# Neighbourhood attention (group B): the scale moved onto the queries, the column mask folded into the bias table on the host, and the on-chip table preparation removed

A Trainium2 kernel in raw Bass, reviewed for correctness before it was run.

## The reference

~~~python
import math
import jax
import jax.numpy as jnp
from jax import lax
import numpy as np
D_MODEL = 1024
BATCH = 1
SEQ = 512
DEPTH = 2
GROUP_WIDTH = D_MODEL // 4
HEAD_DIM = 64
N_HEADS_A = GROUP_WIDTH // HEAD_DIM
DIFF_DH = HEAD_DIM // 2
N_HEADS_B = GROUP_WIDTH // HEAD_DIM
CONV_CH = GROUP_WIDTH
CONV_GROUPS = 4
CONV_K = 31
N_HEADS_D = GROUP_WIDTH // HEAD_DIM
DILATED_CFG = ((128, 1), (512, 4), (2048, 16))
GRID_W = 64
NA_KH_MAX = 8
NA_KW = 16
ROPE_THETA = 10000.0
Q_BLOCK = 128
N_GROUPS = 4
EXPERTS_PER_GROUP = 8
N_EXPERTS = N_GROUPS * EXPERTS_PER_GROUP
TOP_K_INNER = 2
D_EXPERT = D_MODEL // 2
MOE_BLOCK = 256
EPS = 1e-6
NEG_INF = -1e30
W_A = 3 * N_HEADS_A * HEAD_DIM
W_B = 3 * N_HEADS_B * HEAD_DIM
W_C = 2 * CONV_CH
W_D = 3 * N_HEADS_D * HEAD_DIM
P_IN = W_A + W_B + W_C + W_D
kernel_name = "hybrid_parallel_mixer_hmoe_block"
F32 = jnp.float32
def rms_norm(x, g):
    xf = x.astype(F32)
    y = xf * lax.rsqrt(jnp.mean(xf * xf, axis=-1, keepdims=True) + EPS)
    return (y * g.astype(F32)).astype(x.dtype)
def rotary(x):
    s, d = x.shape[1], x.shape[-1]
    inv = ROPE_THETA ** (-jnp.arange(0, d, 2, dtype=F32) / d)
    ang = jnp.arange(s, dtype=F32)[:, None] * inv[None, :]
    shp = (1, s) + (1,) * (x.ndim - 3) + (d // 2,)
    cos, sin = jnp.cos(ang).reshape(shp), jnp.sin(ang).reshape(shp)
    xf = x.astype(F32)
    x1, x2 = xf[..., : d // 2], xf[..., d // 2:]
    return jnp.concatenate([x1 * cos - x2 * sin, x2 * cos + x1 * sin], axis=-1).astype(x.dtype)
def diff_attention(q, k, v, lam_params, subln_g, layer_idx):
    b, s, h = q.shape[:3]
    lam_init = 0.8 - 0.6 * math.exp(-0.3 * layer_idx)
    lp = lam_params.astype(F32)
    lam = jnp.exp(jnp.sum(lp[0] * lp[1])) - jnp.exp(jnp.sum(lp[2] * lp[3])) + lam_init
    q, k = rotary(q), rotary(k)
    scale = DIFF_DH ** -0.5
    nqb = s // Q_BLOCK
    qb = jnp.moveaxis(q.reshape(b, nqb, Q_BLOCK, h, 2, DIFF_DH), 1, 0)
    def block(qi):
        sc = jnp.einsum('bqhce,bkhce->bhcqk', qi, k).astype(F32) * scale
        p = jax.nn.softmax(sc, axis=-1)
        a = p[:, :, 0] - lam * p[:, :, 1]
        return jnp.einsum('bhqk,bkhe->bqhe', a.astype(v.dtype), v)
    o = jnp.moveaxis(lax.map(block, qb), 0, 1).reshape(b, s, h, 2 * DIFF_DH)
    o = rms_norm(o, subln_g) * (1.0 - lam_init)
    return o.reshape(b, s, h * 2 * DIFF_DH)
def neighborhood_attention(q, k, v, rpb):
    b, s, h, e = q.shape
    rows = s // GRID_W
    kh = min(NA_KH_MAX, rows)
    kw = NA_KW
    qg = q.reshape(b, rows, GRID_W, h, e)
    kg = k.reshape(b, rows, GRID_W, h, e)
    vg = v.reshape(b, rows, GRID_W, h, e)
    ri = jnp.arange(rows)
    ci = jnp.arange(GRID_W)
    row_start = jnp.clip(ri - kh // 2, 0, rows - kh)
    row_idx = row_start[:, None] + jnp.arange(kh)[None, :]
    col_start = jnp.clip(ci - kw // 2, 0, GRID_W - kw)
    col_ok = (ci[None, :] >= col_start[:, None]) & (ci[None, :] < col_start[:, None] + kw)
    kr = kg[:, row_idx]
    vr = vg[:, row_idx]
    dr = row_idx - ri[:, None] + NA_KH_MAX - 1
    dc = jnp.clip(ci[None, :] - ci[:, None], -(kw - 1), kw - 1) + kw - 1
    bias = rpb.astype(F32)[:, dr[:, None, :, None], dc[None, :, None, :]]
    sc = jnp.einsum('bijhe,biawhe->bhijaw', qg, kr).astype(F32) * (e ** -0.5) + bias[None]
    sc = jnp.where(col_ok[:, None, :], sc, NEG_INF)
    p = jax.nn.softmax(sc.reshape(b, h, rows, GRID_W, kh * GRID_W), axis=-1).reshape(sc.shape)
    o = jnp.einsum('bhijaw,biawhe->bijhe', p.astype(v.dtype), vr)
    return o.reshape(b, s, h * e)
def conformer_conv(u, w_dw, b_dw, g_n, b_n):
    a, g = jnp.split(u, 2, axis=-1)
    z = a * jax.nn.sigmoid(g)
    z = lax.conv_general_dilated(
        z, w_dw[:, None, :].astype(z.dtype), window_strides=(1,),
        padding=[(CONV_K // 2, CONV_K // 2)], dimension_numbers=('NWC', 'WIO', 'NWC'),
        feature_group_count=CONV_CH) + b_dw.astype(z.dtype)
    b, s, ch = z.shape
    zf = z.astype(F32).reshape(b, s, CONV_GROUPS, ch // CONV_GROUPS)
    mu = jnp.mean(zf, axis=-1, keepdims=True)
    var = jnp.mean(jnp.square(zf - mu), axis=-1, keepdims=True)
    zn = ((zf - mu) * lax.rsqrt(var + EPS)).reshape(b, s, ch) * g_n.astype(F32) + b_n.astype(F32)
    return jax.nn.silu(zn).astype(u.dtype)
def dilated_branch(q, k, v, dilation, n_side):
    b, s, h, e = q.shape
    L = s // dilation
    blk = n_side
    nb = -(-L // blk)
    Lp = nb * blk
    def split(t):
        return t.reshape(b, L, dilation, h, e).transpose(0, 2, 1, 3, 4).reshape(b * dilation, L, h, e)
    qs, ks, vs = split(q), split(k), split(v)
    qb = jnp.pad(qs, ((0, 0), (0, Lp - L), (0, 0), (0, 0))).reshape(-1, nb, blk, h, e)
    def band(t):
        tp = jnp.pad(t, ((0, 0), (blk, Lp - L + blk), (0, 0), (0, 0))).reshape(-1, nb + 2, blk, h, e)
        return jnp.concatenate([tp[:, :-2], tp[:, 1:-1], tp[:, 2:]], axis=2)
    kb, vb = band(ks), band(vs)
    qpos = jnp.arange(nb)[:, None] * blk + jnp.arange(blk)[None, :]
    kpos = jnp.arange(nb)[:, None] * blk - blk + jnp.arange(3 * blk)[None, :]
    rel = kpos[:, None, :] - qpos[:, :, None]
    ok = (jnp.abs(rel) <= n_side) & (kpos[:, None, :] >= 0) & (kpos[:, None, :] < L)
    sc = jnp.einsum('ncqhe,nckhe->nhcqk', qb, kb).astype(F32) * (e ** -0.5)
    sc = jnp.where(ok, sc, NEG_INF)
    m = jnp.max(sc, axis=-1, keepdims=True)
    pe = jnp.exp(sc - m)
    l = jnp.sum(pe, axis=-1, keepdims=True)
    o = jnp.einsum('nhcqk,nckhe->ncqhe', (pe / l).astype(v.dtype), vb)
    lse = (m + jnp.log(l))[..., 0]
    def merge(t):
        t = t.reshape((b, dilation, Lp) + t.shape[2:])[:, :, :L]
        t = jnp.swapaxes(t, 1, 2)
        return t.reshape((b, s) + t.shape[3:])
    o = merge(o.reshape(b * dilation, Lp, h, e))
    lse = merge(jnp.transpose(lse, (0, 2, 3, 1)).reshape(b * dilation, Lp, h))
    return o, lse
def dilated_attention(q, k, v):
    b, s, h, e = q.shape
    q, k = rotary(q), rotary(k)
    outs, lses = [], []
    for window, dil in DILATED_CFG:
        o, lse = dilated_branch(q, k, v, dil, window // (2 * dil))
        outs.append(o)
        lses.append(lse)
    wts = jax.nn.softmax(jnp.stack(lses, axis=0), axis=0)
    o = jnp.einsum('gbsh,gbshe->bshe', wts, jnp.stack(outs, axis=0).astype(F32))
    return o.astype(v.dtype).reshape(b, s, h * e)
def expert_dispatch(xt, eid, gates, w_gate, w_up, w_down):
    T, d = xt.shape
    A = T * TOP_K_INNER
    flat_e = eid.reshape(-1)
    flat_tok = jnp.repeat(jnp.arange(T), TOP_K_INNER, total_repeat_length=A)
    flat_g = gates.reshape(-1)
    order = jnp.argsort(flat_e)
    se, stok, sg = flat_e[order], flat_tok[order], flat_g[order]
    counts = jnp.bincount(flat_e, length=N_EXPERTS)
    seg_start = jnp.cumsum(counts) - counts
    padded = (counts + MOE_BLOCK - 1) // MOE_BLOCK * MOE_BLOCK
    pad_end = jnp.cumsum(padded)
    pad_start = pad_end - padded
    dest = pad_start[se] + jnp.arange(A) - seg_start[se]
    nblk = A // MOE_BLOCK + N_EXPERTS
    buf_tok = jnp.zeros((nblk * MOE_BLOCK,), jnp.int32).at[dest].set(stok.astype(jnp.int32))
    blk_e = jnp.minimum(jnp.searchsorted(pad_end, jnp.arange(nblk) * MOE_BLOCK, side='right'), N_EXPERTS - 1)
    xb = xt[buf_tok].reshape(nblk, MOE_BLOCK, d)
    def run(args):
        xe, e_i = args
        hdn = jax.nn.silu(xe @ w_gate[e_i]) * (xe @ w_up[e_i])
        return hdn @ w_down[e_i]
    yb = lax.map(run, (xb, blk_e)).reshape(nblk * MOE_BLOCK, d)
    contrib = yb[dest].astype(F32) * sg[:, None]
    return jnp.zeros((T, d), F32).at[stok].add(contrib).astype(xt.dtype)
def hier_moe(h, w_rg, w_re, w_gate, w_up, w_down):
    b, s, d = h.shape
    xt = h.reshape(-1, d)
    lg = (xt @ w_rg).astype(F32)
    pg = jax.nn.softmax(lg, axis=-1)
    grp = jnp.argmax(lg, axis=-1)
    p_grp = jnp.take_along_axis(pg, grp[:, None], axis=-1)
    le = jnp.einsum('td,gde->tge', xt, w_re).astype(F32)
    le = jnp.take_along_axis(le, grp[:, None, None], axis=1)[:, 0]
    top_v, top_i = lax.top_k(le, TOP_K_INNER)
    gates = p_grp * jax.nn.softmax(top_v, axis=-1)
    eid = grp[:, None] * EXPERTS_PER_GROUP + top_i
    return expert_dispatch(xt, eid, gates, w_gate, w_up, w_down).reshape(b, s, d)
def setup_inputs(seed: int = 0) -> dict:
    key = jax.random.key(seed)
    ks = jax.random.split(key, 24)
    L, D = DEPTH, D_MODEL
    nrm = lambda k, shp, sc: jax.random.normal(k, shp, F32) * sc
    return {
        "x": nrm(ks[0], (BATCH, SEQ, D), 1.0),
        "c": nrm(ks[1], (BATCH, D), 1.0),
        "w_ada": nrm(ks[2], (L, D, 6 * D), 0.5 * D ** -0.5),
        "b_ada": nrm(ks[3], (L, 6 * D), 0.01),
        "g_norm1": 1.0 + nrm(ks[4], (L, D), 0.05),
        "g_norm2": 1.0 + nrm(ks[5], (L, D), 0.05),
        "w_in": nrm(ks[6], (L, D, P_IN), D ** -0.5),
        "diff_lambda": nrm(ks[7], (L, 4, DIFF_DH), 0.1),
        "diff_subln": 1.0 + nrm(ks[8], (L, 2 * DIFF_DH), 0.05),
        "na_rpb": nrm(ks[9], (L, N_HEADS_B, 2 * NA_KH_MAX - 1, 2 * NA_KW - 1), 0.05),
        "conv_dw": nrm(ks[10], (L, CONV_K, CONV_CH), CONV_K ** -0.5),
        "conv_b": nrm(ks[11], (L, CONV_CH), 0.01),
        "conv_norm_g": 1.0 + nrm(ks[12], (L, CONV_CH), 0.05),
        "conv_norm_b": nrm(ks[13], (L, CONV_CH), 0.01),
        "w_out": nrm(ks[14], (L, D, D), D ** -0.5),
        "w_router_group": nrm(ks[15], (L, D, N_GROUPS), D ** -0.5),
        "w_router_expert": nrm(ks[16], (L, N_GROUPS, D, EXPERTS_PER_GROUP), D ** -0.5),
        "w_exp_gate": nrm(ks[17], (L, N_EXPERTS, D, D_EXPERT), D ** -0.5),
        "w_exp_up": nrm(ks[18], (L, N_EXPERTS, D, D_EXPERT), D ** -0.5),
        "w_exp_down": nrm(ks[19], (L, N_EXPERTS, D_EXPERT, D), D_EXPERT ** -0.5),
        "g_final": 1.0 + nrm(ks[20], (D,), 0.05),
    }
def reference(x, c, w_ada, b_ada, g_norm1, g_norm2, w_in, diff_lambda, diff_subln, na_rpb,
              conv_dw, conv_b, conv_norm_g, conv_norm_b, w_out, w_router_group, w_router_expert,
              w_exp_gate, w_exp_up, w_exp_down, g_final):
    b, s, d = x.shape
    ca = jax.nn.silu(c)
    for l in range(DEPTH):
        mod = ca @ w_ada[l] + b_ada[l]
        sh1, sc1, gt1, sh2, sc2, gt2 = [m[:, None, :] for m in jnp.split(mod, 6, axis=-1)]
        h = rms_norm(x, g_norm1[l]) * (1.0 + sc1) + sh1
        proj = h @ w_in[l]
        pa, pb, pc, pd = jnp.split(proj, [W_A, W_A + W_B, W_A + W_B + W_C], axis=-1)
        qa, ka, va = jnp.split(pa, 3, axis=-1)
        ya = diff_attention(qa.reshape(b, s, N_HEADS_A, 2, DIFF_DH),
                            ka.reshape(b, s, N_HEADS_A, 2, DIFF_DH),
                            va.reshape(b, s, N_HEADS_A, HEAD_DIM),
                            diff_lambda[l], diff_subln[l], l)
        qb_, kb_, vb_ = [t.reshape(b, s, N_HEADS_B, HEAD_DIM) for t in jnp.split(pb, 3, axis=-1)]
        yb = neighborhood_attention(qb_, kb_, vb_, na_rpb[l])
        yc = conformer_conv(pc, conv_dw[l], conv_b[l], conv_norm_g[l], conv_norm_b[l])
        qd, kd, vd = [t.reshape(b, s, N_HEADS_D, HEAD_DIM) for t in jnp.split(pd, 3, axis=-1)]
        yd = dilated_attention(qd, kd, vd)
        mix = jnp.concatenate([ya, yb, yc, yd], axis=-1) @ w_out[l]
        x = x + gt1 * mix
        h2 = rms_norm(x, g_norm2[l]) * (1.0 + sc2) + sh2
        x = x + gt2 * hier_moe(h2, w_router_group[l], w_router_expert[l],
                               w_exp_gate[l], w_exp_up[l], w_exp_down[l])
    return rms_norm(x, g_final)
_drawn_inputs = setup_inputs
def setup_inputs(seed=0):
    import zlib
    import numpy as np
    out = dict(_drawn_inputs(seed))
    spreads = {}
    factors = {'b_ada': 3.309,
     'g_norm1': 3.564,
     'diff_lambda': 6.464,
     'diff_subln': 4.313,
     'na_rpb': 8.0,
     'conv_b': 8.0,
     'conv_norm_g': 5.059,
     'conv_norm_b': 24.344}
    for name, (base, spread) in spreads.items():
        noise = np.random.default_rng([zlib.crc32(name.encode()), seed]).standard_normal(out[name].shape)
        drawn = base * np.exp(spread * noise) if base else spread * noise
        out[name] = jnp.asarray(drawn.astype(out[name].dtype))
    for name, factor in factors.items():
        out[name] = (out[name] * factor).astype(out[name].dtype)
    return out
~~~

## The kernel before

This version passed the check below.

Parts that the change does not touch are left out, as marked.

~~~python
import itertools
from contextlib import ExitStack
import concourse.bass as bass
from concourse import mybir
ALU = mybir.AluOpType
ACT = mybir.ActivationFunctionType
AX_X = mybir.AxisListType.X
F32 = mybir.dt.float32
I32 = mybir.dt.int32
U32 = mybir.dt.uint32
P = 128
D, S, DEPTH = 1024, 512, 2
TT = S // P
KD = D // P
NMOD = 6
GW = D // 4
HD = 64
DIFF = HD // 2
NH = GW // HD
P_IN = 3 * GW * 3 + 2 * GW
TAPS = 31
HALO = TAPS // 2
GRID_W, GRID_H, NA_W = 64, S // 64, 16
RPB_H, RPB_W = 15, 31
NG, EPG = 4, 8
NE = NG * EPG
DE = D // 2
KE = DE // P
NLOG = NG + NE
EPS = 1e-6
NEG = -1e30
HALF = P // 2
CAP = P
NBLK = S // CAP
SLOTS = 6
UNITS_ADA = NMOD * D // 512
WIN_COLS = [(8 * GW, 512), (6 * GW, 512), (10 * GW, 256), (0, 512), (2 * GW, 256), (3 * GW, 512), (5 * GW, 256)]
ADA_STEPS = [1, 9, 12, 29]
NORM1_UNITS = 4
GROUPS = "DAB"
FIRST_F = {"A": 0, "B": 2, "C": 4, "D": 6}
NO_SLOT = 4096
SUBLN_INIT = [0.8 - 0.6 * 2.718281828459045 ** (-0.3 * i) for i in range(DEPTH)]
CONSTS = {"ident": 128, "before": 128, "groupmean": 128, "ones": 1, "iota": P, "ids": 2 * TT, "bit": NE, "first": NG,
          "fold32": 32, "cosA": TT * DIFF, "sinA": TT * DIFF, "cosD": TT * HD, "sinD": TT * HD, "colmask": GRID_W, "eps": 1}
C_AT, _n = {}, 0
for _k, _w in CONSTS.items():
    C_AT[_k] = _n
    _n += _w
NCONST = _n
UNITS = [(g, hp, t, h) for g in GROUPS for hp in range(2) for t in range(TT) for h in (range(2) if g == "A" else [None])]
NU = len(UNITS)
FIRST_U = {g: min(u for u in range(NU) if UNITS[u][0] == g) for g in GROUPS}
LAST_U = {g: max(u for u in range(NU) if UNITS[u][0] == g) for g in GROUPS}
PAIR_OF = [2 * TT * GROUPS.index(g) + TT * hp + t for g, hp, t, h in UNITS]
NPAIR = PAIR_OF[-1] + 1
LAG = {"D": 2, "A": 3, "B": 2}
TURN_STEP = [u + LAG[UNITS[u][0]] for u in range(NU)]
NSTEP = NU + LAG["B"] + 1
NPROB = 4
MEAN_STEP = NU + 1
MOD_LAG = 2
K_EARLY, K_B, K_A = [4, 5, 6, 7], [2, 3], [0, 1]
K_OUT = K_EARLY + K_B + K_A
TAPS_FIRST, TAPS_QK = 16, 5
NSMALL = 2 * TAPS + 7
# ... lines 67 to 70 left out
BOTH_CLOSE = TURN_STEP[LAST_U["A"]] + 1
# ... lines 72 to 77 left out
NMAXIMA, NEXPS = maxima_before(NU), exps_before(NU)
ADA_EARLY = [[(l, u) for u in range(NORM1_UNITS, UNITS_ADA) if u // 2 % 3 == 2] for l in range(DEPTH)]
ADA_LATER = [[(l, u) for u in range(NORM1_UNITS, UNITS_ADA) if u // 2 % 3 != 2] for l in range(DEPTH)]
WIN_FIRST = 4
ADA_NEXT = [[(l + 1, u) for u in range(NORM1_UNITS) if l + 1 < DEPTH] for l in range(DEPTH)]
# ... lines 83 to 95 left out
ORDER = unit_order()
UNIT = {key: n for n, key in enumerate(ORDER)}
HOME, FEATURES, WORK, PIECES = SLOTS, SLOTS + 1, SLOTS + 2, SLOTS + 3
NBUF = SLOTS + 4
NEXP = 3 * NE
TURN = NBUF
LAST_PIECES = 3
ATT = [[n for n, key in enumerate(ORDER) if key[0] != "exp" and key[1] in ((l,) if l else (0, 1)) and (n < UNIT["exp", 0, 0]) == (l == 0)]
# ... lines 104 to 120 left out
RING, BUF = plan_buffers()
# ... lines 122 to 137 left out
NMAP = 2 * NU
def view(t, offset, dims):
    return bass.AP(t.tensor if isinstance(t, bass.AP) else t, offset, dims)
def plan_banks():
    used, at = [0] * 8, {}
    turn = {"mm": 0, "tr": 0, "o": 0, "xT": 0, "x2": 0}
    rings = {"mm": [0, 1, 2], "tr": [4, 5], "o": [6], "xT": [3, 4, 5, 6], "x2": [4, 5, 6]}
    def take(key, where):
        if isinstance(where, str):
            b = rings[where][turn[where] % len(rings[where])]
# ... lines 148 to 225 left out
def program(nc, a):
    bank_of = plan_banks()
    ctx = ExitStack()
    with ctx:
        def sb(name, shape, dt=F32):
            return ctx.enter_context(nc.sbuf_tensor(name, shape, dt))
        def sem(name):
            return ctx.enter_context(nc.semaphore(name))
        def dram(name, shape, dt=F32):
            return nc.dram_tensor(name, shape, dt, kind="Internal").ap()
        xn2_d = [dram(f"xn2_d{l}", (S, D)) for l in range(DEPTH)]
        yexp_d = [dram(f"yexp_d{l}", (2 * S, D)) for l in range(DEPTH)]
        ps = ctx.enter_context(nc.psum_tensor("ps", [P, 8, 512], F32))
# ... lines 239 to 257 left out
        masks = sb("masks", [P, 2, S])
        bias_t = [qkT[g].rearrange("p f s -> p (f s)") for g in "DA"]
        probs = work[:, 0:NPROB * S].rearrange("p (i s) -> p i s", i=NPROB)
        prob = [probs[:, i, :] for i in range(NPROB)]
# ... lines 262 to 270 left out
        early_sum = [arena[:, 4096 + 512 * i:4096 + 512 * i + 512] for i in range(4)]
        cst = sb("cst", [P, NCONST])
        C = {k: cst[:, C_AT[k]:C_AT[k] + w] for k, w in CONSTS.items()}
        ca = sb("ca", [P, KD])
        csil = sb("csil", [P, KD])
        ones = view(cst, C_AT["ones"], [[NCONST, P], [0, P]])
        modb = sb("modb", [P, DEPTH * NMOD, KD])
        gcol = sb("gcol", [P, 2, DEPTH, KD])
        modc = sb("modc", [P, 4, KD])
        lamrow = probT[0][:, 0, :]
        lam = probT[0][:, 1, 0:2 * DIFF]
        neglam = sb("neglam", [P, 4])
        small = sb("small", [P, NSMALL])
# ... lines 284 to 320 left out
        weight_rows = [[place[:, 512 * i:512 * i + 512] for i in range(KD)] for place in places] \
            + [[piece[:, i:i + 512] for part in pieces for at, piece in part for i in range(0, piece.shape[1], 512)]]
        gfin = [(0, cst[:, C_AT["cosA"]:C_AT["cosA"] + 768]), (768, rT[:, :, :].rearrange("p i q -> p (i q)"))]
        dil = masks[:, :, :].rearrange("p a s -> p (a s)")[:, 0:2 * S - P]
        list_parts = prob[3][:, 0:P]
# ... lines 326 to 334 left out
        drained = [sem(f"bank_drained{b}") for b in range(8)]
        consts_in, x_in = sem("consts_in"), sem("x_in")
        params_in = sem("params_in")
        table_in = sem("table_in")
        silu_ready = sem("silu_ready")
        dve_chain, pool_chain = sem("dve_chain"), sem("pool_chain")
        ada_in = sem("ada_in")
        mod_ready = sem("mod_ready")
        early_ready = sem("early_sum_ready")
        sq_summed = sem("sq_summed")
        sq_ready = sem("sq_ready")
        sqA_ready = sem("sqA_ready")
        rinv_ready, rT_ready = sem("rinv_ready"), sem("rT_ready")
        xs_ready = sem("xs_ready")
        halo_ready = sem("halo_ready")
        sig_ready = sem("sig_ready")
        rot_ready = sem("rot_ready")
        max_ready = sem("max_ready")
        exp_ready = sem("exp_ready")
        mix_ready = sem("mix_ready")
        yA_ready = sem("yA_ready")
        bias_in, bias_ready = sem("bias_in"), sem("bias_ready")
        conv_done = [sem(f"conv_done{f}") for f in range(2)]
        stat_ready = sem("stat_ready")
        norm_ready = sem("norm_ready")
        conv_ready, conv_silu = sem("conv_ready"), sem("conv_silu")
        mixed, mixed_last = sem("mixed"), sem("mixed_last")
        router_ready = sem("router_ready")
        xn_out = sem("xn_out")
        rin_ready, rexp_ready = sem("rin_ready"), sem("rexp_ready")
        hots_ready = sem("hots_ready")
        slots_ready = sem("slots_ready")
        gidx_ready, more_ready = sem("gidx_ready"), sem("more_ready")
        xg_in = [sem(f"xg_in{j}") for j in range(2)]
        yrow_out = [sem(f"yrow_out{j}") for j in range(2)]
        lower_in = [sem(f"lower_rows_in{t}") for t in range(TT)]
        yrow_in = [sem(f"upper_rows_in{t}") for t in range(TT)]
        over_ready = sem("over_ready")
        over_w = [sem(f"over_weights{l}") for l in range(DEPTH)]
        over_xg = [sem(f"over_tokens{l}") for l in range(DEPTH)]
        over_pe = [sem(f"over_pe{l}") for l in range(DEPTH)]
        over_act = [sem(f"over_act{l}") for l in range(DEPTH)]
        over_dve = [sem(f"over_dve{l}") for l in range(DEPTH)]
# ... lines 378 to 382 left out
        N_PARAMS, N_TABLES = 4, 2
        def bank(key):
            return ps[:, bank_of[key][0], :]
        def bank4(key):
            return bank(key).rearrange("p (a s) -> p a s", a=4)
        def fills(ins, key):
            ins.then_inc(filled[bank_of[key][0]], 1)
        def drains(ins, key):
            ins.then_inc(drained[bank_of[key][0]], 1)
        def await_filled(eng, key):
# ... lines 393 to 402 left out
        def last_use(unit):
# ... lines 404 to 410 left out
            return (l, "out", TT - 1, u) if kind == "wout" else None
        def unit_probs(u):
            k = u % 2 if u < FIRST_U["A"] else (u - FIRST_U["A"]) % 3
            return (late_probs[:, 0, :], late_probs[:, 1, :]) if k == 2 else (prob[2 * k], prob[2 * k + 1])
        def await_unit_probs(eng, l, u):
            if u < 2:
                await_filled(eng, (l, "qkT", "B", TT - 1))
            elif u == FIRST_U["A"] + 2:
                await_filled(eng, (l, "o", PAIR_OF[LAST_U["D"]]))
# ... lines 420 to 440 left out
        NQK = len(GROUPS) * TT
        def prob_of(n):
            return prob[n % NPROB]
        def await_prob(eng, l, n):
            n -= NPROB
            if n >= 0:
                await_filled(eng, (l, "qkT", GROUPS[n // TT], n % TT))
        def expert_bank(l, b):
            return bank_of[(l, "exp", b)][1]
        HE = NE // 2
        def route(dve, link, ada_turned, mod_out, l):
# ... lines 452 to 463 left out
            W = 2 * (S + 2 * HALO)
# ... lines 465 to 640 left out
        def _(sp):
# ... lines 642 to 655 left out
            sp.dma_start(ca[:, :], a["c"].rearrange("b (p k) -> (b p) k", k=KD)).then_inc(consts_in, 16)
            sp.dma_start(cst[:, :], a["consts"]).then_inc(consts_in, 16)
            for u in range(NORM1_UNITS):
                load_ada(0, u)
# ... lines 660 to 757 left out
        def _(pool):
# ... lines 759 to 766 left out
            for l in range(DEPTH):
# ... lines 768 to 771 left out
                for n in range(2):
                    row = (3 * n + 2) * D
                    pool.dma_start(gate[:, n, :], view(a["b_ada"], l * NMOD * D + row, [[0, P], [1, D]])).then_inc(params_in, 16)
                pool.dma_start(lamrow, view(a["diff_lambda"], l * 4 * DIFF, [[0, P], [1, 4 * DIFF]])).then_inc(params_in, 16)
                pool.dma_start(small[:, :], a["small"][l]).then_inc(params_in, 16)
                pool.dma_start(wr[:, :, :].rearrange("p k e -> p (k e)"), a["router"][l]).then_inc(table_in, 16)
                pool.dma_start(dil[:, :], a["dilation"]).then_inc(table_in, 16)
                pool.wait_ge(params_in, 16 * N_PARAMS * (l + 1))
                pool.wait_ge(table_in, 16 * N_TABLES * (l + 1))
                rows_b = RPB_H - 1
                await_filled(pool, (l, "v", "B", TT - 1))
                for f in range(2):
                    pool.wait_ge(conv_silu, 2 * l + f + 1)
                    pool.tensor_copy(yT[:, FIRST_F["C"] + f, :], z[:, f, HALO:HALO + S]).then_inc(conv_ready, 1)
                for hp in range(2):
                    await_drained(pool, (l, "score", LAST_U["DA"[hp]], 1))
                    for h in range(2):
                        for up in range(2):
                            n = rows_b * GRID_W
                            pool.dma_start(bias_t[hp][GRID_W * up:GRID_W * up + GRID_W, n * h:n * h + n],
                                           a["rpb"][l, 2 * hp + h, :, GRID_W * (1 - up):GRID_W * (1 - up) + n])\
                                .then_inc(bias_in, 16)
                    pool.wait_ge(bias_in, 128 * l + 64 * (hp + 1))
                    for h in range(2):
                        n = rows_b * GRID_W
                        tab = bias_t[hp][:, n * h:n * h + n].rearrange("p (r w) -> p r w", w=GRID_W)
                        cm = view(cst, C_AT["colmask"], [[NCONST, P], [0, rows_b], [1, GRID_W]])
                        link(pool.tensor_scalar(tab, tab, HD ** 0.5, None, ALU.mult))
                        pool.tensor_tensor(tab, tab, cm, ALU.add).then_inc(bias_ready, 1)
                for t in range(TT - 1):
                    for n in range(2):
                        await_drained(pool, (l, "out", t, n))
                        xh = x[:, t, 512 * n:512 * n + 512]
                        pool.tensor_tensor(xh, xh, tmp[:, n, :], ALU.add).then_inc(mixed, 1)
                if l == DEPTH - 1:
                    for n in range(2):
                        await_drained(pool, (l, "out", TT - 1, n))
                    for c0, part in gfin:
                        pool.dma_start(part, view(a["g_final"], c0, [[0, P], [1, part.shape[1]]])).then_inc(gfin_in, 16)
                pool.wait_ge(xn_out, 16 * TT * (l + 1))
                for j in range(2):
                    link(pool.memset(xg[j], 0.0))
                words = wide_words(pool, l)
                def gather(e):
                    def body(w):
                        if e == 0:
                            pool.wait_ge(gidx_ready, l + 1)
                        if e >= 2:
                            pool.wait_ge(filled[4], expert_bank(l, 4) + e - 1)
                        pool.indirect_dma_start(xg[e % 2][0:w, :], None, xn2_d[l],
# ... lines 822 to 855 left out
        def _(pe):
# ... lines 857 to 861 left out
            def transposed_x(l, which, tiles=range(TT)):
                for t in tiles:
# ... lines 864 to 867 left out
                    for half in range(2):
                        key = (l, f"xT{which}", t, half)
                        await_free(pe, key)
                        for q in range(4):
                            k = 4 * half + q
                            last = pe.transpose(bank4(key)[:, q, :], (xs if which == 1 else x)[:, t, k:D:KD], ident)
                        fills(last, key)
            def ada(l, u):
# ... lines 876 to 878 left out
                for r in range(2):
                    for q in range(4):
                        k = 4 * r + q
                        last = pe.matmul(bank(key)[32 * q:32 * q + 32, :], view(csil, k, [[KD, P], [0, 32]]), slot(unit)[:, k, :],
                                         start=(r == 0), stop=(r == 1), tile_position=(0, 32 * q))
                fills(last, key)
            def mod(l, u, part):
# ... lines 886 to 892 left out
                if turned_columns(l, u):
                    picked = tmp[:, part, :].rearrange("p (h k r) -> p h k r", h=2, k=KD)
                    for h in range(2):
                        q0 = p0 + 32 * h
                        last = pe.matmul(bank(key)[q0:q0 + 32, 0:KD], C["fold32"], picked[:, h, :, 0],
                                         start=True, stop=True, tile_position=(0, q0))
                    fills(last, key)
# ... lines 900 to 918 left out
            for l in range(DEPTH):
# ... lines 920 to 985 left out
                def scores(u):
                    g, hp, t, h = UNITS[u]
                    if u == FIRST_U[g]:
                        await_drained(pe, (l, "qkT", g, TT - 1))
                    for c in range(2):
                        await_free(pe, (l, "score", u, c))
# ... lines 992 to 1248 left out
        def _(act):
# ... lines 1250 to 1254 left out
            def root_mean_square(t, before):
                s = ssum[:, t:t + 1]
                act.activation(xs[:, t, :], x[:, t, :], ACT.Square, accum_out=s).then_inc(sq_summed, 1)
                act.wait_ge(sq_summed, before + 1)
                act.activation(s, s, ACT.Sqrt, scale=1.0 / D, bias=C["eps"]).then_inc(sq_ready, 1)
            def squares(l, which, tiles=range(TT)):
                for t in tiles:
# ... lines 1262 to 1264 left out
            def modulate(l, tiles=range(TT)):
                act.wait_ge(mod_ready, UNITS_ADA * l + NORM1_UNITS)
                for t in tiles:
                    key = (l, "xT1", t, 0)
                    await_filled(act, key)
                    for q in range(4):
                        last = act.activation(hT[:, q, P * t:P * t + P], bank4(key)[:, q, :], ACT.Identity,
                                              scale=modc[:, 1, q:q + 1], bias=modc[:, 0, q:q + 1])
                    drains(last, key)
            def mixed_turned(l, t):
                key = (l, "xT2", t, 0)
                await_filled(act, key)
                drains(act.activation(hT[:, 0:4, P * t:P * t + P], bank4(key), ACT.Copy), key)
            def ada_out(l, u, part):
                await_filled(act, (l, "ada", u))
                drains(act.activation(tmp[:, part, :], bank((l, "ada", u)), ACT.Copy, scale=1 / 32), (l, "ada", u))
            def combine(l):
                yv = yexp_d[l].rearrange("(k t p) d -> t k p d", k=2, p=P)
                act.activation(spare[:, 0:1], C["eps"], ACT.Sqrt)
                act.wait_ge(yrow_out[0], 16 * HE * (l + 1))
                act.wait_ge(yrow_out[1], 16 * (HE * (l + 1) - 1))
# ... lines 1286 to 1290 left out
                for t in range(TT):
                    act.wait_ge(x_done, TT * l + t + 1)
                    root_mean_square(t, TT * (2 * l + 2) + t)
                    if l + 1 < DEPTH and t >= 2:
                        modulate(l + 1, [t - 2])
                if l + 1 < DEPTH:
                    modulate(l + 1, [TT - 2, TT - 1])
            for l in range(DEPTH):
                if l == 0:
                    for u in range(2):
                        ada_out(0, u, u)
                    act.wait_ge(x_in, 16)
                    squares(l, 1)
                if l == 0:
                    modulate(l)
                for gi_, g in enumerate(GROUPS):
                    def qk_out(t):
                        key = (l, "qkT", g, t)
                        if g == "B" and t == 0:
                            await_filled(act, (l, "mod", ADA_EARLY[l][-1][1]))
                        await_filled(act, key)
                        drains(act.activation(qkT[g][:, :, P * t:P * t + P], bank4(key), ACT.Copy), key)
                    if g == "B":
                        act.activation(spare[:, 1:2], C["eps"], ACT.Sqrt)
                    for t in range(2):
                        qk_out(t)
                    if g == "D":
                        act.wait_ge(rot_ready, NQK * l + TT)
                        for f in range(2):
                            key = (l, "conv_in", 2 * f)
                            await_filled(act, key)
                            drains(act.activation(tmp[:, f, :], bank(key), ACT.Sigmoid), key)
                        act.wait_ge(rin_lam, l + 1)
                        act.activation(neglam[:, 0:2], neglam[:, 0:2], ACT.Exp).then_inc(rexp_lam, 1)
                    for t in range(TT):
                        key = (l, "v", g, t)
                        await_filled(act, key)
                        drains(act.activation(v[g][:, t, :], bank(key)[:, 0:GW], ACT.Copy), key)
                        if t < 2:
                            qk_out(t + 2)
                        if g == "B" and t == 0:
                            for f in range(2):
                                key = (l, "var", f)
                                await_filled(act, key)
                                drains(act.activation(tmp[:, f, :], bank(key), ACT.Sqrt, bias=C["eps"]), key)
                            act.activation(spare[:, 2:3], C["eps"], ACT.Silu)
                        if g == "B" and t >= 2:
                            f = t - 2
                            act.wait_ge(norm_ready, 2 * l + f + 1)
                            zc = z[:, f, HALO:HALO + S]
                            act.activation(zc, zc, ACT.Silu, scale=convp[:, 1, f:f + 1], bias=convp[:, 2, f:f + 1])\
                                .then_inc(conv_silu, 1)
                            if f:
                                act.activation(spare[:, 3:4], C["eps"], ACT.Exp)
                def expo(u):
                    g = UNITS[u][0]
                    for c in range(2):
                        n, dst = 2 * u + c, unit_probs(u)[c]
                        act.wait_ge(max_ready, NMAXIMA * l + maxima_before(u) + (1 if g == "A" else c + 1))
                        if g == "A":
                            if c == 0:
                                await_unit_probs(act, l, u)
                            key = (l, "score", u, c)
                            drains(act.activation(dst[:, :], bank(key), ACT.Exp, bias=negm[:, n:n + 1],
                                                  accum_out=lsum[:, n:n + 1]), key)
                        else:
                            act.activation(dst[:, :], dst[:, :], ACT.Exp, scale=-1.0, bias=negm[:, n:n + 1],
                                           accum_out=lsum[:, n:n + 1]).then_inc(exp_ready, 1)
                def prob_out(u):
                    g, _, _, head = UNITS[u]
                    j = PAIR_OF[u]
                    for h in range(1 if g == "A" else 2):
# ... lines 1363 to 1368 left out
                        dst = probT[2 * (j % 2) + (head if g == "A" else h)]
                        drains(act.activation(dst, bank4(key), ACT.Copy), key)
                def rinv_out(u):
                    j = PAIR_OF[u]
                    await_filled(act, (l, "o", j))
                    if j >= 2:
                        await_drained(act, (l, "o", j - 2))
                    act.activation(rT[:, j % 2, :], bank((l, "o", j))[:, P:2 * P], ACT.Copy).then_inc(rT_ready, 1)
                for i in range(NSTEP + 1):
                    for u in closed_at(i - 1):
# ... lines 1379 to 1390 left out
                    if i == MEAN_STEP + 1:
                        for f in range(2):
                            key = (l, "meanA", f)
                            await_filled(act, key)
                            drains(act.activation(sqA[:, f, :], bank(key), ACT.Sqrt, bias=C["eps"]), key)
                for t in range(TT + 1):
                    if t:
# ... lines 1398 to 1424 left out
                def expert_hidden(e, j):
                    act.wait_ge(filled[2], at(2, e) + 1)
                    if not isinstance(e, int) or e >= 1:
                        act.wait_ge(filled[6], at(6, e))
                    act.activation(hidT.rearrange("p c s -> p (c s)"), ps[:, 2, :], ACT.Copy).then_inc(drained[2], 1)
                expert_tokens(0, 0)
                expert_silu(0, 0)
# ... lines 1432 to 1448 left out
                with on_overflow(act, l):
                    with act.Fori(0, NE * (NBLK - 1)) as n:
# ... lines 1451 to 1457 left out
                        act.wait_ge(over_pe[l], 4 * n + 3)
                        act.activation(hidT.rearrange("p c s -> p (c s)"), ps[:, 2, :], ACT.Copy).then_inc(over_act[l], 1)
                with on_overflow(act, l):
                    act.wait_ge(over_out[l], 16 * NE * (NBLK - 1))
                combine(l)
        @block.vector
        def _(dve):
# ... lines 1465 to 1523 left out
            for l in range(DEPTH):
# ... lines 1525 to 1546 left out
                def centre(f):
                    key = (l, "mean", f)
                    zc = z[:, f, HALO:HALO + S]
                    await_filled(dve, key)
                    drains(dve.tensor_tensor(zc, conv[f], bank(key), ALU.subtract), key)
                    await_drained(dve, key)
                    dve.tensor_tensor(tmp[:, f, :], zc, zc, ALU.mult).then_inc(stat_ready, 1)
# ... lines 1554 to 1558 left out
                def gate_inputs():
# ... lines 1560 to 1564 left out
                    for f in range(2):
                        key = (l, "conv_in", 2 * f + 1)
                        await_drained(dve, (l, "conv_in", 2 * f))
                        await_filled(dve, key)
                        drains(dve.tensor_tensor(z[:, f, HALO:HALO + S], bank(key), tmp[:, f, :], ALU.mult), key)
                    dve.wait_ge(rexp_lam, l + 1)
                    link(dve.tensor_tensor(neglam[:, 2:3], neglam[:, 1:2], neglam[:, 0:1], ALU.subtract))
# ... lines 1572 to 1586 left out
                for gi_, g in enumerate(GROUPS):
                    for t in range(TT):
# ... lines 1589 to 1611 left out
                        if g == "B":
                            drains(dve.tensor_copy(dst[:, :], bank(key)), key)
                            dve.wait_ge(drained[bank_of[key][0]], bank_of[key][1] + 1)
                            dve.sem_inc(rot_ready, 1)
                            continue
                        w = HD if g == "D" else DIFF
                        hw, ng = w // 2, 512 // w
                        cos = view(cst, C_AT["cos" + g] + w * t, [[NCONST, P], [0, ng], [1, w]])
                        src = bank(key).rearrange("p (g w) -> p g w", w=w)
                        tc = tmp[:, 0, :].rearrange("p (g w) -> p g w", w=w)
                        tsn = tmp[:, 1, :].rearrange("p (g w) -> p g w", w=w)
                        dve.tensor_tensor(tc, src, cos, ALU.mult)
                        for half in range(2):
                            sin = view(cst, C_AT["sin" + g] + w * t + hw * half, [[NCONST, P], [0, ng], [1, hw]])
                            last = dve.tensor_tensor(tsn[:, :, hw * half:hw * half + hw], src[:, :, hw * (1 - half):hw * (2 - half)],
                                                     sin, ALU.mult)
                        drains(last, key)
                        await_drained(dve, key)
                        dve.tensor_tensor(dst[:, :], tmp[:, 0, :], tmp[:, 1, :], ALU.add).then_inc(rot_ready, 1)
                for f in range(2):
                    deviate(f)
                def maxima(u):
                    g, hp, t, _ = UNITS[u]
                    if g == "A":
                        for c in range(2):
                            await_filled(dve, (l, "score", u, c))
                        b = bank_of[(l, "score", u, 0)][0]
                        dve.tensor_reduce(negm[:, 2 * u:2 * u + 2], ps[:, b:b + 2, :], AX_X, ALU.max, negate=True).then_inc(max_ready, 1)
                        return
                    if g == "B":
                        dve.wait_ge(bias_ready, 4 * l + 2 * (hp + 1))
                    await_unit_probs(dve, l, u)
                    for h in range(2):
                        key, n = (l, "score", u, h), 2 * u + h
                        if g == "D":
                            table = dil[:, P * (TT - 1 - t):P * (TT - 1 - t) + S]
                        else:
                            first = (RPB_H - 1) * GRID_W * h + (GRID_H - 2 - 2 * t) * GRID_W
                            table = bias_t[hp][:, first:first + S]
                        await_filled(dve, key)
                        drains(dve.tensor_tensor_reduce(unit_probs(u)[h][:, :], bank(key), table, -HD ** -0.5, 3.0e38, ALU.add, ALU.min,
                                                        negm[:, n:n + 1]), key)
                        await_drained(dve, key)
                        dve.sem_inc(max_ready, 1)
                def sums_inverted(u):
                    dve.wait_ge(exp_ready, NEXPS * l + exps_before(u) + 2)
                    dve.reciprocal(rinv[:, 2 * u:2 * u + 2], lsum[:, 2 * u:2 * u + 2]).then_inc(rinv_ready, 1)
                def mix(u):
                    n = 2 * u
                    for c in range(2):
                        await_drained(dve, (l, "score", u, c))
                    link(dve.reciprocal(rinv[:, n:n + 2], lsum[:, n:n + 2]))
                    link(dve.scalar_tensor_tensor(coef[:, 0:1], lsum[:, n:n + 1], neglam[:, 2:3], rinv[:, n + 1:n + 2], ALU.mult, ALU.mult))
                    p0, p1 = unit_probs(u)
                    dve.scalar_tensor_tensor(p0[:, :], p1[:, :], coef[:, 0:1], p0[:, :], ALU.mult, ALU.add).then_inc(mix_ready, 1)
                def heads_out(u):
                    g, hp, t, _ = UNITS[u]
                    j = PAIR_OF[u]
                    key = (l, "o", j)
                    await_filled(dve, key)
                    dve.wait_ge(rT_ready, NPAIR * l + j + 1)
                    drains(dve.tensor_tensor(yT[:, FIRST_F[g] + hp, P * t:P * t + P], bank(key)[:, 0:P], rT[:, j % 2, :], ALU.mult), key)
                def squares_a():
                    await_drained(dve, (l, "o", PAIR_OF[LAST_U["A"]]))
# ... lines 1676 to 1711 left out
                def columns(v):
                    return view(modc, v * KD, [[4 * KD, P], [1, KD], [0, NLOG]])
                dve.tensor_tensor(router, wr[:, :, :], columns(3), ALU.mult).then_inc(router_ready, 1)
                link(dve.tensor_tensor(shifted, wr[:, :, :], columns(2), ALU.mult))
                dve.tensor_reduce(shift_sum, shifted.rearrange("p k e -> p e k"), AX_X, ALU.add).then_inc(router_ready, 1)
                for t in range(TT + 1):
                    if t < TT:
                        for n in range(2):
                            key = (l, "out", t, n)
                            await_filled(dve, key)
                            if t:
                                dve.wait_ge(mixed, 2 * ((TT - 1) * l + t - 1) + n + 1)
                            drains(dve.tensor_tensor(tmp[:, n, :], bank(key), gate[:, 0, 512 * n:512 * n + 512], ALU.mult), key)
                            if t == TT - 1:
                                await_drained(dve, key)
                                xh = x[:, t, 512 * n:512 * n + 512]
                                dve.tensor_tensor(xh, xh, tmp[:, n, :], ALU.add).then_inc(mixed_last, 1)
                    if t == 0:
                        key = (l, "router_shift")
                        await_filled(dve, key)
                        drains(dve.tensor_copy(shift_row, bank(key)[:, 0:NLOG]), key)
                    if t:
                        mixed_turned(l, t - 1)
# ... lines 1735 to 1752 left out
_INS = ["x", "c", "na_rpb", "w_ada", "b_ada", "g_norm1", "g_norm2", "w_in", "diff_lambda", "w_out", "w_exp_gate", "w_exp_up",
        "w_exp_down", "g_final"]
def packed(inputs):
    import numpy as np
    taps = np.moveaxis(inputs["conv_dw"], 1, 2).reshape(DEPTH, 2, P, TAPS).transpose(0, 2, 1, 3).reshape(DEPTH, P, 2 * TAPS)
    rows = np.stack([inputs[k].reshape(DEPTH, 2, P) for k in ("conv_b", "conv_norm_g", "conv_norm_b")], 1)
    gains = np.tile(inputs["diff_subln"], (1, 2)).reshape(DEPTH, P, 1)
    small = np.concatenate([taps, rows.transpose(0, 3, 1, 2).reshape(DEPTH, P, 6), gains], 2)
    experts = np.moveaxis(inputs["w_router_expert"], 1, 2).reshape(DEPTH, D, NE)
    router = np.concatenate([inputs["w_router_group"], experts], 2).reshape(DEPTH, P, KD * NLOG)
    return np.ascontiguousarray(small), np.ascontiguousarray(router)
def shape_constants():
    import numpy as np
    out = {}
    out["ident"] = np.eye(P)
    out["before"] = np.triu(np.ones((P, P)), 1)
    out["groupmean"] = np.kron(np.eye(2), np.ones((HD, HD)) / HD)
    out["ones"] = np.ones((P, 1))
    out["iota"] = np.tile(np.arange(P), (P, 1))
    out["ids"] = np.arange(2 * TT)[None] * P + np.arange(P)[:, None] + 1
    out["bit"] = np.tile(2.0 ** (np.arange(NE) // 2), (P, 1))
    out["first"] = np.tile(np.arange(NG, 0, -1), (P, 1))
    for g, w in (("A", DIFF), ("D", HD)):
        inv = np.float32(10000.0) ** (-np.arange(0, w, 2, dtype=np.float32) / np.float32(w))
        ang = (np.arange(S, dtype=np.float32)[:, None] * inv.astype(np.float32)[None, :]).astype(np.float64)
        fold = DIFF ** -0.25 if g == "A" else 1.0
        cos, sin = fold * np.cos(ang), fold * np.sin(ang)
        for name, tab in (("cos", np.concatenate([cos, cos], 1)), ("sin", np.concatenate([-sin, sin], 1))):
            out[name + g] = tab.reshape(TT, P, w).transpose(1, 0, 2).reshape(P, TT * w)
    col = np.arange(GRID_W)
    start = np.clip(col - NA_W // 2, 0, GRID_W - NA_W)
    ok = (col[None] >= start[:, None]) & (col[None] < start[:, None] + NA_W)
    out["colmask"] = np.tile(np.where(ok, 0.0, NEG), (2, 1))
    out["eps"] = np.full((P, 1), EPS)
    out["fold32"] = np.tile(np.eye(32), (4, 1))
    table = np.concatenate([out[k] for k in CONSTS], 1).astype(np.float32)
    rel = np.arange(2 * S - P)[None] - (S - P) - np.arange(P)[:, None]
    count = sum(((rel % dil == 0) & (np.abs(rel) <= win // (2 * dil) * dil)).astype(int)
                for win, dil in ((128, 1), (512, 4), (2048, 16)))
    dil = np.where(count > 0, HD ** 0.5 * np.log(np.maximum(count, 1)), NEG).astype(np.float32)
    return table, dil
def kernel(**inputs):
    import numpy as np
    import concourse.bacc as bacc
    from concourse.bass_utils import run_bass_kernel_spmd
    nc = bacc.Bacc("TRN2", target_bir_lowering=False, num_devices=1, dynamic_dma_scratch_size=2048)
    arrays = {n: np.ascontiguousarray(inputs[n]) for n in _INS}
    arrays["small"], arrays["router"] = packed({k: np.asarray(v) for k, v in inputs.items()})
    col = np.arange(GRID_W)
    dc = np.clip(col[None] - col[:, None], -(RPB_W // 2), RPB_W // 2) + RPB_W // 2
    arrays["rpb"] = np.ascontiguousarray(np.moveaxis(arrays.pop("na_rpb")[..., dc], 2, 3)).reshape(DEPTH, NH, GRID_W, RPB_H * GRID_W)
    arrays["consts"], arrays["dilation"] = shape_constants()
    aps = {n: nc.dram_tensor(f"in_{n}", v.shape, mybir.dt.from_np(v.dtype), kind="ExternalInput").ap()
           for n, v in arrays.items()}
    aps["out"] = nc.dram_tensor("out_0", (1, S, D), F32, kind="ExternalOutput").ap()
    program(nc, aps)
    r = run_bass_kernel_spmd(nc, [{f"in_{n}": v for n, v in arrays.items()}], core_ids=[0])
    return r.results[0]["out_0"]
~~~

## The change

The change removes the GpSimd pass that scaled each relative-position bias table by `HD ** 0.5` and added the column mask. The host now writes `NEG` into the masked entries of `rpb`. The scalar engine multiplies group B's queries by `HD ** -0.5` as it copies them out of PSUM, so the table is used as loaded and the fused add-and-min runs with scale -1.0. The Vector engine waits directly for the table's DMAs, and both the `colmask` constant and the `bias_ready` semaphore disappear.

~~~diff
--- before.py
+++ after.py
@@ -41,9 +41,9 @@
 FIRST_F = {"A": 0, "B": 2, "C": 4, "D": 6}
 NO_SLOT = 4096
 SUBLN_INIT = [0.8 - 0.6 * 2.718281828459045 ** (-0.3 * i) for i in range(DEPTH)]
 CONSTS = {"ident": 128, "before": 128, "groupmean": 128, "ones": 1, "iota": P, "ids": 2 * TT, "bit": NE, "first": NG,
-          "fold32": 32, "cosA": TT * DIFF, "sinA": TT * DIFF, "cosD": TT * HD, "sinD": TT * HD, "colmask": GRID_W, "eps": 1}
+          "fold32": 32, "cosA": TT * DIFF, "sinA": TT * DIFF, "cosD": TT * HD, "sinD": TT * HD, "eps": 1}
 C_AT, _n = {}, 0
 for _k, _w in CONSTS.items():
     C_AT[_k] = _n
     _n += _w
@@ -352,9 +352,9 @@
         max_ready = sem("max_ready")
         exp_ready = sem("exp_ready")
         mix_ready = sem("mix_ready")
         yA_ready = sem("yA_ready")
-        bias_in, bias_ready = sem("bias_in"), sem("bias_ready")
+        bias_in = sem("bias_in")
         conv_done = [sem(f"conv_done{f}") for f in range(2)]
         stat_ready = sem("stat_ready")
         norm_ready = sem("norm_ready")
         conv_ready, conv_silu = sem("conv_ready"), sem("conv_silu")
@@ -790,15 +790,8 @@
                             n = rows_b * GRID_W
                             pool.dma_start(bias_t[hp][GRID_W * up:GRID_W * up + GRID_W, n * h:n * h + n],
                                            a["rpb"][l, 2 * hp + h, :, GRID_W * (1 - up):GRID_W * (1 - up) + n])\
                                 .then_inc(bias_in, 16)
-                    pool.wait_ge(bias_in, 128 * l + 64 * (hp + 1))
-                    for h in range(2):
-                        n = rows_b * GRID_W
-                        tab = bias_t[hp][:, n * h:n * h + n].rearrange("p (r w) -> p r w", w=GRID_W)
-                        cm = view(cst, C_AT["colmask"], [[NCONST, P], [0, rows_b], [1, GRID_W]])
-                        link(pool.tensor_scalar(tab, tab, HD ** 0.5, None, ALU.mult))
-                        pool.tensor_tensor(tab, tab, cm, ALU.add).then_inc(bias_ready, 1)
                 for t in range(TT - 1):
                     for n in range(2):
                         await_drained(pool, (l, "out", t, n))
                         xh = x[:, t, 512 * n:512 * n + 512]
@@ -1308,9 +1301,12 @@
                         key = (l, "qkT", g, t)
                         if g == "B" and t == 0:
                             await_filled(act, (l, "mod", ADA_EARLY[l][-1][1]))
                         await_filled(act, key)
-                        drains(act.activation(qkT[g][:, :, P * t:P * t + P], bank4(key), ACT.Copy), key)
+                        if g == "B":
+                            act.activation(qkT[g][:, 0:2, P * t:P * t + P], bank4(key)[:, 0:2, :], ACT.Copy, scale=HD ** -0.5)
+                        f = 2 if g == "B" else 0
+                        drains(act.activation(qkT[g][:, f:4, P * t:P * t + P], bank4(key)[:, f:4, :], ACT.Copy), key)
                     if g == "B":
                         act.activation(spare[:, 1:2], C["eps"], ACT.Sqrt)
                     for t in range(2):
                         qk_out(t)
@@ -1638,9 +1634,9 @@
                         b = bank_of[(l, "score", u, 0)][0]
                         dve.tensor_reduce(negm[:, 2 * u:2 * u + 2], ps[:, b:b + 2, :], AX_X, ALU.max, negate=True).then_inc(max_ready, 1)
                         return
                     if g == "B":
-                        dve.wait_ge(bias_ready, 4 * l + 2 * (hp + 1))
+                        dve.wait_ge(bias_in, 128 * l + 64 * (hp + 1))
                     await_unit_probs(dve, l, u)
                     for h in range(2):
                         key, n = (l, "score", u, h), 2 * u + h
                         if g == "D":
@@ -1648,9 +1644,9 @@
                         else:
                             first = (RPB_H - 1) * GRID_W * h + (GRID_H - 2 - 2 * t) * GRID_W
                             table = bias_t[hp][:, first:first + S]
                         await_filled(dve, key)
-                        drains(dve.tensor_tensor_reduce(unit_probs(u)[h][:, :], bank(key), table, -HD ** -0.5, 3.0e38, ALU.add, ALU.min,
+                        drains(dve.tensor_tensor_reduce(unit_probs(u)[h][:, :], bank(key), table, -HD ** -0.5 if g == "D" else -1.0, 3.0e38, ALU.add, ALU.min,
                                                         negm[:, n:n + 1]), key)
                         await_drained(dve, key)
                         dve.sem_inc(max_ready, 1)
                 def sums_inverted(u):
@@ -1778,12 +1774,8 @@
         fold = DIFF ** -0.25 if g == "A" else 1.0
         cos, sin = fold * np.cos(ang), fold * np.sin(ang)
         for name, tab in (("cos", np.concatenate([cos, cos], 1)), ("sin", np.concatenate([-sin, sin], 1))):
             out[name + g] = tab.reshape(TT, P, w).transpose(1, 0, 2).reshape(P, TT * w)
-    col = np.arange(GRID_W)
-    start = np.clip(col - NA_W // 2, 0, GRID_W - NA_W)
-    ok = (col[None] >= start[:, None]) & (col[None] < start[:, None] + NA_W)
-    out["colmask"] = np.tile(np.where(ok, 0.0, NEG), (2, 1))
     out["eps"] = np.full((P, 1), EPS)
     out["fold32"] = np.tile(np.eye(32), (4, 1))
     table = np.concatenate([out[k] for k in CONSTS], 1).astype(np.float32)
     rel = np.arange(2 * S - P)[None] - (S - P) - np.arange(P)[:, None]
@@ -1799,9 +1791,12 @@
     arrays = {n: np.ascontiguousarray(inputs[n]) for n in _INS}
     arrays["small"], arrays["router"] = packed({k: np.asarray(v) for k, v in inputs.items()})
     col = np.arange(GRID_W)
     dc = np.clip(col[None] - col[:, None], -(RPB_W // 2), RPB_W // 2) + RPB_W // 2
-    arrays["rpb"] = np.ascontiguousarray(np.moveaxis(arrays.pop("na_rpb")[..., dc], 2, 3)).reshape(DEPTH, NH, GRID_W, RPB_H * GRID_W)
+    start = np.clip(col - NA_W // 2, 0, GRID_W - NA_W)
+    inside = (col[None] >= start[:, None]) & (col[None] < start[:, None] + NA_W)
+    placed = np.where(inside, arrays.pop("na_rpb")[..., dc], np.float32(NEG))
+    arrays["rpb"] = np.ascontiguousarray(np.moveaxis(placed, 2, 3)).reshape(DEPTH, NH, GRID_W, RPB_H * GRID_W)
     arrays["consts"], arrays["dilation"] = shape_constants()
     aps = {n: nc.dram_tensor(f"in_{n}", v.shape, mybir.dt.from_np(v.dtype), kind="ExternalInput").ap()
            for n, v in arrays.items()}
     aps["out"] = nc.dram_tensor("out_0", (1, S, D), F32, kind="ExternalOutput").ap()
~~~

## The check

The check is the build for the chip, then a run in the instruction-level simulator with its race detector on. The run must end, and the outputs must be finite and agree with the reference within bounds. The ways it can end:

A. it passes
B. a data race: two accesses to the same memory (SBUF, PSUM or DRAM) that nothing orders, a PSUM bank conflict among them
C. a semaphore race: a wait that different increments can meet, or an increment or clear that is not ordered with a wait and can change what the wait sees
D. deadlock or hang: instructions wait on each other for ever, whether the build finds the cycle, the simulator stops, or the run times out
E. NaN or inf turns up in an output or on the way
F. wrong values: finite, but they differ from the reference by more than the check allows
G. a read of memory that was never written or still holds another tile's data, or an access out of bounds
H. the build refuses the kernel: no space, an operand or instruction that the hardware rules do not allow, or a check of the builder such as low-precision accumulation
I. the chip stops the program with an error

## The review, before the run

**Numerics.** Before, the stored value was `(q·k + 8·bias + mask) * -1/8`. Now it is `(q·k/8 + bias) * -1`. The factor 1/8 is a power of two, so scaling q is exact. A masked entry becomes about 1e30 after negation. It loses the min, and `ACT.Exp` with scale -1.0 turns it into 0. Every row keeps 16 open columns in each grid row, so no row is fully masked. Group D keeps `-HD ** -0.5`. Safe.

**Host table.** `inside` is indexed [query column, key column], the same axes as `dc`, and it broadcasts over depth, head and row offset before the `moveaxis`. `np.float32(NEG)` keeps the dtype. The mask matches the old `colmask`, whose two copies served the two partition halves. Safe.

**Constants.** `gfin` overwrites 768 columns from `cosA`: 128+128+256+256. That ends exactly before `eps`, which now follows `sinD`. Safe.

**qkT["B"] copy.** Two activations replace one, and `drains` sits on the second. `modulate` already uses this form, with several activations and the increment on the last. The two column ranges 0:2 and 2:4 are disjoint and cover all four. The 512 projected columns start at `3 * GW`, so blocks 0 and 1 should be the queries. `ACT.Copy` with a scale is already used in `ada_out`. Safe.

**Reuse of qkT["D"] and qkT["A"] as tables.** The pool still runs `await_drained(pool, (l, "score", LAST_U["DA"[hp]], 1))` before each hp's DMAs, so the last reads of the queries and keys precede the overwrite. Each flat table needs 2·896 = 1792 of 2048 columns. Safe.

**Deadlock.** Eight DMAs per layer give 128, and the largest wait in layer l is 128·(l+1). The pool's own `await_drained` gates are unchanged. No cycle found.

**bias_in is the doubtful place.** The four DMAs of hp 0 add 64, and the four of hp 1 add another 64 to the same semaphore. The old code ran `pool.wait_ge(bias_in, 128 * l + 64 * (hp + 1))` after issuing each hp. This also kept hp 1's DMAs from being issued until all of hp 0's had landed.

That wait is gone. Between the two batches the pool now waits only for the last group A score to be drained. That drain is ACT's `expo(23)`, which needs `max_ready` for unit 23. Nothing visible on that path waits for hp 0's table.

The first wait on `bias_in` is now DVE's, in `maxima(24)`, which comes after `maxima(23)`. So `expo(23)`, the pool's release and hp 1's DMAs can all precede DVE's wait or run beside it.

With both batches outstanding, `dve.wait_ge(bias_in, 128 * l + 64 * (hp + 1))` at l=0, hp=0 asks for 64 out of a possible 128. Any mix can supply it, for example three finished hp 0 DMAs plus 16 counts from hp 1. DVE would then read a `bias_t[0]` that is only partly loaded. Layer 1 repeats this, with 192 out of a possible 256.

Sharing the pool queue does not help. The Trainium skill's page on DMA bandwidth and descriptors says that DMAs on the same queue do not complete in order, and that two in flight on one semaphore can meet a wait early.

In typical timing hp 0's batch is issued about sixteen units before hp 1's, so the values would probably be right. The race detector judges ordering rather than luck. Elsewhere the code keeps per-slot DMA semaphores such as `xg_in[j]` and `lower_in[t]`. A semaphore per hp, or a retained pool wait, would close this.

**Cross-layer.** DVE's wait for 128 in layer 0 covers all of that layer's DMAs. Layer 1's DMAs come after later work that depends on it. Safe.

The place that deserves the least trust is the hp 0 wait on the shared `bias_in`.

Chances: A 0.20, B 0.08, C 0.65, D 0.01, E 0.01, F 0.03, G 0.01, H 0.01, I 0.00.

Forecast: C

## The result

The version failed with a semaphore race.

~~~text
SemaphoreRace: Pool (I-1223) increments semaphore 167:bias_in from 64 to 80 and is not ordered after DVE (I-11380)'s wait for it >= 64, which can be met by Pool (I-1218) (incremented it to 16), Pool (I-1219) (incremented it to 32), Pool (I-1220) (incremented it to 48), Pool (I-1221) (incremented it to 64) and also by Pool (I-1219) (incremented it to 32), Pool (I-1220) (incremented it to 48), Pool (I-1221) (incremented it to 64) and this update: on hardware the wait may pass after either.
~~~

## The repair

A later version passed the same check. Against the failing version:

~~~diff
--- before.py
+++ after.py
@@ -347,19 +347,19 @@
         rinv_ready, rT_ready = sem("rinv_ready"), sem("rT_ready")
         xs_ready = sem("xs_ready")
         halo_ready = sem("halo_ready")
         sig_ready = sem("sig_ready")
         rot_ready = sem("rot_ready")
         max_ready = sem("max_ready")
         exp_ready = sem("exp_ready")
         mix_ready = sem("mix_ready")
         yA_ready = sem("yA_ready")
-        bias_in = sem("bias_in")
+        bias_in = [sem(f"bias_in{hp}") for hp in range(2)]
         conv_done = [sem(f"conv_done{f}") for f in range(2)]
         stat_ready = sem("stat_ready")
         norm_ready = sem("norm_ready")
         conv_ready, conv_silu = sem("conv_ready"), sem("conv_silu")
         mixed, mixed_last = sem("mixed"), sem("mixed_last")
         router_ready = sem("router_ready")
         xn_out = sem("xn_out")
         rin_ready, rexp_ready = sem("rin_ready"), sem("rexp_ready")
         hots_ready = sem("hots_ready")
@@ -784,19 +784,19 @@
                     pool.wait_ge(conv_silu, 2 * l + f + 1)
                     pool.tensor_copy(yT[:, FIRST_F["C"] + f, :], z[:, f, HALO:HALO + S]).then_inc(conv_ready, 1)
                 for hp in range(2):
                     await_drained(pool, (l, "score", LAST_U["DA"[hp]], 1))
                     for h in range(2):
                         for up in range(2):
                             n = rows_b * GRID_W
                             pool.dma_start(bias_t[hp][GRID_W * up:GRID_W * up + GRID_W, n * h:n * h + n],
                                            a["rpb"][l, 2 * hp + h, :, GRID_W * (1 - up):GRID_W * (1 - up) + n])\
-                                .then_inc(bias_in, 16)
+                                .then_inc(bias_in[hp], 16)
                 for t in range(TT - 1):
                     for n in range(2):
                         await_drained(pool, (l, "out", t, n))
                         xh = x[:, t, 512 * n:512 * n + 512]
                         pool.tensor_tensor(xh, xh, tmp[:, n, :], ALU.add).then_inc(mixed, 1)
                 if l == DEPTH - 1:
                     for n in range(2):
                         await_drained(pool, (l, "out", TT - 1, n))
                     for c0, part in gfin:
@@ -1629,19 +1629,19 @@
                 def maxima(u):
                     g, hp, t, _ = UNITS[u]
                     if g == "A":
                         for c in range(2):
                             await_filled(dve, (l, "score", u, c))
                         b = bank_of[(l, "score", u, 0)][0]
                         dve.tensor_reduce(negm[:, 2 * u:2 * u + 2], ps[:, b:b + 2, :], AX_X, ALU.max, negate=True).then_inc(max_ready, 1)
                         return
                     if g == "B":
-                        dve.wait_ge(bias_in, 128 * l + 64 * (hp + 1))
+                        dve.wait_ge(bias_in[hp], 64 * (l + 1))
                     await_unit_probs(dve, l, u)
                     for h in range(2):
                         key, n = (l, "score", u, h), 2 * u + h
                         if g == "D":
                             table = dil[:, P * (TT - 1 - t):P * (TT - 1 - t) + S]
                         else:
                             first = (RPB_H - 1) * GRID_W * h + (GRID_H - 2 - 2 * t) * GRID_W
                             table = bias_t[hp][:, first:first + S]
                         await_filled(dve, key)
~~~

## Why

The fault lies in what the change did to `bias_in`. All eight table DMAs of a layer add 16 to this one semaphore, four for hp 0 and then four for hp 1. Before the change, Pool ran `pool.wait_ge(bias_in, 128 * l + 64 * (hp + 1))` after each batch, so hp 1's DMAs could not be issued until hp 0's four had landed. DVE waited on a separate compute semaphore, `bias_ready`.

The change deleted that Pool wait and moved the same threshold to DVE as `dve.wait_ge(bias_in, 128 * l + 64 * (hp + 1))`. DVE's wait does not hold Pool back. Between the batches Pool now meets only `await_drained(pool, (l, "score", LAST_U["DA"[hp]], 1))`, which for hp 1 names the last A score.

The units count out as D 0–7, A 8–23 and B 24–31. The last A score is drained by ACT in `expo(23)`, after DVE's `maxima(23)`. DVE's first `bias_in` wait is in `maxima(24)`, which is later in DVE's order. Nothing in that chain needs hp 0's table, so hp 1's DMAs may be issued while hp 0's are still in flight and before DVE has passed its wait.

The message fits this arithmetic. A wait for 64 arises only from l=0, hp=0. I-1218 to I-1221 take the semaphore from 0 to 64, which is four times 16, so they are hp 0's batch. I-1223 takes it from 64 to 80, so it is hp 1's first DMA. The tool gives two ways to reach 64: the four hp 0 DMAs, or three of them (without I-1218) plus I-1223. In the second case the wait passes with one piece of `bias_t[0]` still missing. By the same arithmetic, layer 1's hp 0 wait asks for 192 out of a possible 256. The hp 1 waits ask for the layer's whole total and have no such second way.

The repair declares `bias_in = [sem(f"bias_in{hp}") for hp in range(2)]`, increments `bias_in[hp]`, and waits with `dve.wait_ge(bias_in[hp], 64 * (l + 1))`. These three lines work together. Each semaphore now receives exactly 64 per layer, all from one table, so 64 in layer 0 needs all four of that table's DMAs. Layer 1's DMAs wait for layer 1 scores, which DVE reaches only after its layer 0 waits. This is a cure: the wait now means that the table has landed, and the two batches may still overlap.

The repair touches nothing else. The query scale, the host mask, the dropped `colmask` and the `g == "D"` choice of scale are unchanged in the version that passed, so they had no part in the failure.

The evidence does not settle whether values were ever wrong in a run. Restoring the Pool wait between the batches should also close the fault, at the cost of one more Pool wait there, ahead of its wait for the last A score (not run).

## On a chip

Yes, it could do harm: the Trainium skill's page on DMA bandwidth and descriptors reports that two DMAs in flight on one semaphore let a wait pass early on trn2 and leave stale data to be read. Here DVE would add leftover `qkT["D"]` contents instead of bias for part of the table, giving wrong attention with no error. By the code, hp 0's batch is released after unit 7 and hp 1's after unit 23, so this would probably be rare; no chip run is shown.

## The review in hindsight

The forecast was right in letter and in cause. The deciding step was to ask what the deleted Pool wait had also done: "This also kept hp 1's DMAs from being issued until all of hp 0's had landed." The review then traced the remaining gate through `expo(23)` and `maxima(23)` and saw that DVE's first `bias_in` wait comes afterwards, in `maxima(24)`.

Its example, "three finished hp 0 DMAs plus 16 counts from hp 1", is the very combination the tool printed. It also declined to let the shared queue or the likely timing close the suspicion. The per-hp semaphore it proposed is what the repair uses. Apart from the cross-layer wait, whose semaphore and count the repair rewrote, the places it called safe stayed unchanged in the version that passed.

## What to carry to other kernels

When a wait is deleted or moved to another engine, list everything it ordered, including the later DMAs that its own engine would have issued. If several DMA batches share one semaphore, a wait for less than the total outstanding is sound only when the later batches cannot be issued before the earlier ones have landed. Otherwise consider a semaphore for each batch with a wait for that batch's full count, and check that the next round's DMAs on that semaphore cannot be issued before the batch has landed; sharing an issuing queue does not order completions.
